# A change to a kernel

A Trainium2 kernel in raw Bass. Each change is traced through the code before it is run; then its result is given, and at the end why.

## The inputs

From the reference program:

~~~python
D_MODEL = 2048
BATCH = 1
SEQ = 256
DEPTH = 4
GRID_W = 64
CTX_LEN = 256
N_MIXERS = 3
EPS = 1e-6
F_GROUPS = 4
M_HEADS = 8
M_DQK = D_MODEL // (2 * M_HEADS)
M_DV = D_MODEL // M_HEADS
M_QK = M_HEADS * M_DQK
M_V = M_HEADS * M_DV
M_CHUNK = 64
M_IN = 2 * M_QK + 3 * M_V + 4 * M_HEADS
A_HEADS = 16
A_KV = 4
A_HD = 128
A_GROUP = A_HEADS // A_KV
A_Q = A_HEADS * A_HD
A_KVW = A_KV * A_HD
A_IN = 2 * A_Q + 2 * A_KVW
A_BLOCK = 128
A_ROT_AXIS = A_HD // 2
ROPE_THETA = 10000.0
N_FNET = (DEPTH + 2) // 3
N_MLSTM = (DEPTH + 1) // 3
N_ATTN = DEPTH // 3
DEPTH_2 = 1
N_HEADS = 16
HEAD_DIM = 64
N_KV = 4
HEADS_PER_KV = N_HEADS // N_KV
ATTN_WIDTH = N_HEADS * HEAD_DIM
KV_WIDTH = N_KV * HEAD_DIM
N_NSA_BRANCHES = 3
CMP_BLOCK = 32
CMP_STRIDE = 16
CMP_HIDDEN = 4 * HEAD_DIM
SEL_BLOCK = 64
N_SEL = 16
N_FORCED_LOCAL = 2
WINDOW = 512
Q_CHUNK = 32
FORCE_BONUS = 1e4
NEG_INF = -1e30
ROPE_THETA_2 = 500000.0
ROPE_DIM = HEAD_DIM // 4
HEAD_OUT_WIDTH = D_MODEL // N_HEADS
def setup_inputs(seed=0):
    out = dict(first_inputs(seed))
    for name, value in second_inputs(seed + 1).items():
        if name != "x":
            out[name + "_2"] = value
    return out
def setup_inputs(seed=0):
    import zlib
    import numpy as np
    out = dict(_drawn_inputs(seed))
    spreads = {}
    factors = {'norm_g': 3.314,
     'mlstm_hn': 8.0,
     'attn_qn': 8.0,
     'attn_kn': 8.0,
     'q_norm_g_2': 8.0,
     'k_norm_cmp_g_2': 8.0,
     'k_norm_slc_g_2': 8.0,
     'k_norm_swa_g_2': 8.0,
     'cmp_pos_emb_k_2': 8.0,
     'cmp_pos_emb_v_2': 6.128,
     'b_router_group_2': 8.0,
     'b_router_expert_2': 5.835}
    for name, (base, spread) in spreads.items():
        noise = np.random.default_rng([zlib.crc32(name.encode()), seed]).standard_normal(out[name].shape)
        drawn = base * np.exp(spread * noise) if base else spread * noise
        out[name] = __import__('jax').numpy.asarray(drawn.astype(out[name].dtype))
    for name, factor in factors.items():
        out[name] = (out[name] * factor).astype(out[name].dtype)
    return out
~~~

## The kernel

This version passes the check below. Parts that the changes do not touch are left out, as marked.

~~~python
import numpy as np
import concourse.bass as bass
from concourse import mybir
from contextlib import ExitStack
F32 = mybir.dt.float32
I32 = mybir.dt.int32
F32R = mybir.dt.float32r
BF16 = mybir.dt.bfloat16
ALU = mybir.AluOpType
ACT = mybir.ActivationFunctionType
AX = mybir.AxisListType.X
EPS = 1e-6
NB = 16
TWO_PI_A = 6.28125
TWO_PI_B = 0.0019350051879882812
TWO_PI_C = float(2 * np.pi - 6.28125 - 0.0019350051879882812)
# ... lines 17 to 24 stand in the diff
class Ledger:
    def __init__(self):
        self.known, self.now = {}, {}
    def up(self, sig, *names):
        sig.n += sig.step
        for name in names:
            self.now.setdefault(name, []).append((sig.sem, sig.n))
        return sig.sem, sig.step
    def at(self, *names):
        return [t for name in names for t in self.known[name]] if self.known else []
# ... lines 35 to 37 left out
    def last(self, sig):
        return [(sig.sem, sig.n)]
class Once:
    def __init__(self, engine):
        self.engine, self.seen = engine, {}
    def wait_ge(self, *tokens):
        for group in tokens:
            for sem, value in group:
                if value > self.seen.get(id(sem), 0):
                    self.seen[id(sem)] = value
                    self.engine.wait_ge(sem, value)
# ... lines 49 to 56 left out
def _program(nc, I, out, stack):
# ... lines 58 to 61 left out
    XD = nc.dram_tensor("xd", (NB, 128, 512), F32, kind="Internal").ap()
# ... lines 63 to 70 left out
    AR = sb("AR", [128, NAR])
    MOD = sb("MOD", [128, 4, 48, 2])
    ADAB = sb("ADAB", [128, 4, 48])
    NG = sb("NG", [128, 4, 16])
    IDN = sb("IDN", [128, 128])
    ONE = sb("ONE", [128, 128])
# ... lines 77 to 80 left out
    mm_done, hi_done, act_done = sig("mm_done"), sig("hi_done"), sig("act_done")
    lo_dve_done, lo_pool_done = sig("lo_dve_done"), sig("lo_pool_done")
    dve_done, ada_done, pool_done = sig("dve_done"), sig("ada_done"), sig("pool_done")
    w_landed = [sig(f"w{i}_landed", 16) for i in range(R)]
    adap_landed = [sig(f"adap{i}_landed", 16) for i in range(4)]
# ... lines 86 to 88 left out
    const_landed = {n: sig(f"const_{n}_landed", 16) for n in (
        "ident", "first", "gains", "c2", "ct0", "ct3", "mlstm", "attn", "masks", "pos", "nsa_c", "who", "w2", "kc",
        "vc", "ks", "kw", "moe")}
    every = [mm_done, hi_done, act_done, lo_dve_done, lo_pool_done, dve_done, ada_done, pool_done,
             x_stored, out_stored, *w_landed, *adap_landed, *adaw_landed, *x_landed, *const_landed.values()]
    L = Ledger()
    place = {}
    plan = {"src": [], "split": [], "raw": {}, "slots": [], "slot": [], "before": {}, "held": {}, "first": {},
            "slot4": {}, "ada": [], "sp": [], "ring": None, "wide": 0, "dve": set(), "done": False, "ready": False}
    SQR = [AR[:, NAR - 512 * (i + 1):NAR - 512 * i] for i in range(2)]
    MOR = [AR[:, NAR - 1024 + 256 * i:NAR - 768 + 256 * i] for i in range(4)]
    RS = AR[:, NAR - 1536:NAR - 1024]
# ... lines 101 to 107 left out
    def carver(end=NAR - 1536):
        at = [0]
        def carve(size, shape=None, **kw):
            at[0] += size
            assert at[0] <= end, at
            ap = AR[:, at[0] - size:at[0]]
            return ap.rearrange(shape, **kw) if shape else ap
        return carve
    cv = carver()
    F_Z = [cv(512) for _ in range(4)]
# ... lines 118 to 124 stand in the diff
    M_O = cv(1024, "p (t n) -> p t n", t=4)
    M_C = cv(512)
    M_HH = cv(1024, "p (t n) -> p t n", t=4)
    M_P = [cv(1536) for _ in range(2)]
# ... lines 129 to 193 left out
    def F_ORDER():
        gates = [(kind, n) for n in range(NB) for kind in ("gate", "mul")]
# ... lines 196 to 202 left out
    def mod(tag, part, j):
        return ("mod", 0, part, j // 4) if tag == 0 and part < 2 else ("mod", tag, part)
# ... lines 205 to 213 left out
        return plan["slot"][p] if plan["slot"] else 0
    c2 = SML[:, 0:32]
    S2 = c2.rearrange("p (k v) -> p k v", v=2)
# ... lines 217 to 223 stand in the diff
        turn = {"acc": 0, "wrk": 0}
        kept = []
        def bank(b, job):
# ... lines 227 to 231 left out
        def acc(job, keep=False):
            turn["acc"] += 1
            if kept == [(turn["acc"] - 1) % 4]:
                turn["acc"] += 1
            if keep:
                kept[:] = [(turn["acc"] - 1) % 4]
            return bank((turn["acc"] - 1) % 4, job)
# ... lines 239 to 256 left out
        def project(job, sources, n, rhs, ready):
            ps = acc(job)
            numbers = weights(job, sources)
            K = 8 * len(numbers)
            for q, s in enumerate(numbers):
# ... lines 262 to 271 left out
                i.then_inc(*L.up(mm_done, ("used", s), *([("full", job)] if c == K - 1 else [])))
# ... lines 273 to 275 left out
        def tproject(job, sources, tag, cols):
            tbs = range(cols[0] // 128, cols[1] // 128)
            banks = [acc((*job, tb)) for tb in tbs]
            for q, s in enumerate(weights(job, [p for src in sources for p in halves(src)])):
# ... lines 280 to 282 left out
                for tb, ps in zip(tbs, banks):
                    t = slice(128 * tb, 128 * tb + 128)
# ... lines 285 to 287 left out
                        e.matmul(ps[:], HH_[:, c, t], wh[:, k, :], start=c == 0, stop=False)
                        e.matmul(ps[:], HH_[:, c, t], wl[:, k, :], start=False, stop=False)
                        i = e.matmul(ps[:], HL_[:, c, t], wh[:, k, :], start=False, stop=c == 15)
# ... lines 291 to 296 stand in the diff
                w.wait_ge(L.at(("sq", tag, k)))
                i = e.matmul(ps[:, 0:n], ONE[:], SQR[k % 2][:, 0:n], start=False, stop=k == 15)
            i.then_inc(*L.up(mm_done, ("full", ("stat", tag))))
        def outproject(src, tag, cols, sq=None):
# ... lines 301 to 304 left out
            if sq:
                statistics(tag, sq[1] - sq[0])
        def adap(c, pieces):
            for m in pieces:
                wa = ADAP[m % 4].rearrange("p (k n) -> p k n", k=2)
                ps = wrk(("adr", c)) if m == 0 else place[("adr", c)]
                w.wait_ge(L.at(("adap", 8 * c + m)))
                for k in range(2):
                    i = e.matmul(ps[0:2, :], S2[:, 2 * m + k, :], wa[:, k, :], start=m + k == 0, stop=m == 7 and k == 1)
                i.then_inc(*L.up(mm_done, ("adap_used", 8 * c + m), *([("full", ("adr", c))] if m == 7 else [])))
        def adap_turn(c):
            ps = wrk(("adt", c))
            w.wait_ge(L.at(("adrow", c)))
# ... lines 318 to 323 stand in the diff
                ps = (acc if q % 2 else wrk)(("sc", v, q))
                for k in range(4):
                    i = e.matmul(ps[:, 128 * k:128 * k + 128], S2[:, 4 * q + k, v:v + 1].to_broadcast([128, 128]),
                                 IDN[:], start=True, stop=True)
                i.then_inc(*L.up(mm_done, ("full", ("sc", v, q))))
        def fnet(tag, jj, cols):
            a0, b0 = cols
            tbs = list(range(a0 // 128, b0 // 128))
            def dft(g):
                banks = [acc(("dft", tag, g, tb)) for tb in tbs]
                for q, s in enumerate(weights(("dft", tag), halves(I["dft_d"]) if g == 0 else [])):
# ... lines 335 to 337 left out
                    for tb, ps in zip(tbs, banks):
                        t = slice(128 * tb, 128 * tb + 128)
# ... lines 340 to 345 left out
                    i.then_inc(*L.up(mm_done, ("full", ("dft", tag, g, q)), *([("used", s)] if g == 3 else [])))
            def mix(g):
                w.wait_ge(L.at(("ab", tag, g), f"ct{tag}"))
                pairs = list(enumerate(zip(tbs[0::2], tbs[1::2])))
                for i in range(2):
                    ps = wrk(("mix", tag, g, i))
                    for s, blocks in pairs:
                        for at, n, part in ((0, 129, 0), (129, 127, 1)):
                            for tc, tb in enumerate(blocks):
                                m = e.matmul(ps[:, 256 * s + at:256 * s + at + n],
                                             f_ab(tag, g, tb)[part][:, 128 * i:128 * i + 128],
                                             F_CT[:, tc, at:at + n], start=tc == 0, stop=tc == 1)
                    m.then_inc(*L.up(mm_done, ("full", ("mix", tag, g, i))))
                ps = wrk(("mid", tag, g))
                for s, blocks in pairs:
                    for tc, tb in enumerate(blocks):
                        m = e.matmul(ps[0:1, 129 * s:129 * s + 129], f_ab(tag, g, tb)[1][:, 0:1], F_CT[:, tc, 0:129],
# ... lines 363 to 390 stand in the diff
                hproject(("q", h), I["m_q"][h], 1)
            def k_(h):
                hproject(("k", h), I["m_k"][h], 1)
# ... lines 394 to 407 left out
            i.then_inc(*L.up(mm_done, ("full", ("gt",))))
            for h in range(8):
                qk = M_QK[h % 2]
                for d in range(2):
# ... lines 412 to 414 left out
                    e.matmul(ps[:], IDN[0:40, row:row + 1].to_broadcast([40, 128]), M_C[0:40, :], start=True,
                             stop=True).then_inc(*L.up(mm_done, ("full", ("cb", h, d))))
                for k in range(4):
# ... lines 418 to 420 left out
                    e.matmul(ps[:, 0:512 - c0], qk[:, 1, 128 * k:128 * k + 128], qk[:, 0, c0:512], start=True,
                             stop=True).then_inc(*L.up(mm_done, ("full", ("S", h, k)), ("qk_used", h)))
                    if k == 0:
                        z_(h, 0)
                    elif k == 1 and h < 7:
                        z_(h, 1)
                    elif k == 2 and h < 7:
                        q_(h + 1)
                    elif k == 3 and h < 7:
                        k_(h + 1)
                for tb in range(4):
                    for d in range(2):
# ... lines 433 to 439 left out
                        i.then_inc(*L.up(mm_done, ("full", ("pv", h, tb, d)), ("p_used", h), ("v_used", h)))
# ... lines 441 to 444 left out
                for b in range(2):
# ... lines 446 to 450 left out
                    i.then_inc(*L.up(mm_done, ("full", ("mt", h, b)), ("hh_used", h)))
        def attn():
            tproject(("av",), I["a_v"], 2, ALL)
            def rope(job, n):
                p1 = wrk(("r1", *job))
                w.wait_ge(L.at(("sq", *job)))
                e.matmul(p1[:, 0:n], ONE[:], A_SQ[:, 0:n], start=True, stop=True).then_inc(
                    *L.up(mm_done, ("full", ("r1", *job))))
                p2 = wrk(("r2", *job))
                w.wait_ge(L.at(("qg", *job), "attn"))
                e.matmul(p2[:, 0:256], A_ROT, A_QG[:, n - 256:n], start=True, stop=True).then_inc(
                    *L.up(mm_done, ("full", ("r2", *job))))
# ... lines 463 to 471 left out
            def scores(h):
                w.wait_ge(L.at(("rope", "aq", h), ("rope", "ak", h // 4)))
                for tb in range(2):
                    ps = wrk(("as", h, tb))
                    e.matmul(ps[:], A_QT[h % 2][:, 128 * tb:128 * tb + 128], A_KT[:, h // 4, :], start=True,
                             stop=True).then_inc(*L.up(mm_done, ("full", ("as", h, tb)), ("qt_used", h)))
            def turn_rows(h):
                for i_ in range(2):
# ... lines 480 to 485 left out
                    i.then_inc(*L.up(mm_done, ("full", ("at", h, i_)), ("pm_used", h)))
            def values(h):
# ... lines 488 to 493 left out
                i.then_inc(*L.up(mm_done, ("full", ("ao", h)), ("pt_used", h)))
# ... lines 495 to 508 left out
        def nsa():
            c = LAT
            def rope(job, n=256):
                p1 = wrk(("r1", *job))
                w.wait_ge(L.at(("sq", *job), "nsa_c"))
# ... lines 514 to 535 left out
            i.then_inc(*L.up(mm_done, ("full", ("gtr",))))
# ... lines 537 to 542 left out
            for i in range(2):
                for hb in range(2):
                    ps = acc(("hid", i, hb))
                    w.wait_ge(L.at(("mv", i)))
                    for half, p in enumerate(weights(("n_w1", i, hb), halves(I["n_w1"][i, hb]), raw=True)):
# ... lines 548 to 552 left out
                        m.then_inc(*L.up(mm_done, ("wfree", p), ("full", ("hid", i, hb)), "mv_used"))
                if i == 0:
# ... lines 555 to 560 left out
                    m.then_inc(*L.up(mm_done, ("full", ("kc2",))))
                else:
# ... lines 563 to 569 left out
                    m.then_inc(*L.up(mm_done, ("full", ("vc2",)), ("w2_used",)))
# ... lines 571 to 574 left out
            def pool_out(n):
# ... lines 576 to 588 left out
                m.then_inc(*L.up(mm_done, ("full", ("po", n)), *([("wfree", p)] if n % 4 == 3 else [])))
# ... lines 590 to 600 left out
            for tb in range(2):
                for par in range(2):
# ... lines 603 to 608 left out
                    m.then_inc(*L.up(mm_done, ("full", ("cs", tb, par))))
                go(2)
            ob = None
            for h in range(16):
# ... lines 613 to 615 left out
                for tb in range(2):
# ... lines 617 to 622 left out
                    m.then_inc(*L.up(mm_done, ("full", ("ns", h, tb))))
# ... lines 624 to 630 left out
                m.then_inc(*L.up(mm_done, ("full", ("na", h))))
# ... lines 632 to 637 left out
                m.then_inc(*L.up(mm_done, ("full", ("nb", h)), ("np_used", h)))
# ... lines 639 to 647 left out
                e.matmul(ob[b:b + 64, 0:256], N_VC[0:15, g, :], N_PT[0:15, 3, :], start=False,
                         stop=True).then_inc(*L.up(mm_done, ("full", ("no", h - h % 2)), ("npt_used", h)))
                if h % 2:
                    kept.clear()
                    for i in range(2):
# ... lines 653 to 655 left out
                        e.matmul(ps[:, 0:256], N_WHO[64 * i:64 * i + 64, blk, :], N_OT[64 * i:64 * i + 64, :],
                                 start=True, stop=True).then_inc(*L.up(mm_done, ("full", ("nh", hh)), ("ot_used", blk)))
# ... lines 658 to 660 left out
        def moe():
# ... lines 662 to 671 left out
            m.then_inc(*L.up(mm_done, ("full", ("rt",))))
# ... lines 673 to 678 left out
            m.then_inc(*L.up(mm_done, ("full", ("ct",))))
            for n in range(32):
                x = n // 2
                if n % 2 == 0:
                    ps = wrk(("sp", x))
                    w.wait_ge(L.at("e_cr"))
                    e.matmul(ps[:, 0:256], IDN[0:16, x:x + 1].to_broadcast([16, 128]), E_CR[0:16, :], start=True,
                             stop=True).then_inc(*L.up(mm_done, ("full", ("sp", x))))
# ... lines 687 to 703 left out
        statistics("fin", 256)
# ... lines 705 to 710 left out
    def scalar_program(e):
# ... lines 712 to 738 left out
        def root(tag, n):
            ps = place[("stat", tag)]
            w.wait_ge(L.at(("full", ("stat", tag))))
            e.activation(RS[:, 0:n], ps[:, 0:n], ACT.Sqrt, bias=EPSC[:], scale=1.0 / 2048).then_inc(
                *L.up(act_done, ("root", tag), ("free", ("stat", tag))))
        def modnorm(tag, before, cols, free):
            root(before, cols[1] - cols[0])
            cut_to(plan["first"][tag] + NP)
            both = len(segments(cols)) == 2
            for j in range(NB):
# ... lines 749 to 756 stand in the diff
                    sh = MOD[:, tag, j, v:v + 1]
                    w.wait_ge(L.at(("mo", tag, m), mod(tag, 0, j)), L.at(*free))
                    e.activation(HH_[:, j, a:b], mo, ACT.Identity, bias=sh, scale=1.0).then_inc(
# ... lines 760 to 764 left out
        def square(tag, n, cols, src_cols=None):
            a, b = cols
            if n >= 2:
                w.wait_ge(L.at(("sum", tag, n - 2)))
            w.wait_ge(L.at(("x", tag, n)))
            e.activation(SQR[n % 2][:, 0:b - a], YT[:, n, a:b], ACT.Square, scale=1.0).then_inc(
                *L.up(act_done, ("sq", tag, n)))
# ... lines 772 to 776 left out
        def outproject(tag, sq, free):
            w.wait_ge(L.at(*free))
            lag = 3 if tag in (0, 1) else 1
            for n in range(NB):
                along(("out", tag, n))
                if n >= lag:
                    square(tag, n - lag, sq)
            for n in range(NB - lag, NB):
                square(tag, n, sq)
# ... lines 786 to 789 left out
        def adap_row(c):
            w.wait_ge(L.at(("full", ("adr", c))))
            if c >= 2:
                w.wait_ge(L.at(("full", ("adt", c - 2))))
            e.activation(ROWS[c % 2], place[("adr", c)][0:2, :], ACT.Copy, scale=1.0).then_inc(
                *L.up(act_done, ("adrow", c), ("free", ("adr", c))))
# ... lines 796 to 814 left out
        for n in range(NB):
            square("x0", n, ALL)
        load_pieces(-1)
        adap_row(0)
        def fnet(tag, before, jj, cols, free):
# ... lines 820 to 822 left out
            for kind, n in F_ORDER():
                if kind == "dft":
                    if tag == 3 or n == 3:
                        transformed(tag, n, tbs)
                elif kind == "mix":
                    for i in range(2):
# ... lines 829 to 832 left out
                            w.wait_ge(L.at(("sd", tag, n - 1, i)))
                        e.activation(F_Q[i][:, 0:ns, 1:128], ps[:, 0:256 * ns].rearrange("p (s t) -> p s t", s=ns)[:, :, 129:256],
                                     ACT.Copy, scale=MSK[:] if i == 0 else 1.0).then_inc(
# ... lines 836 to 843 stand in the diff
                split_y(tag, n, cols, [])
            outproject(tag, cols, [("y", tag, 15)])
        def mlstm():
            modnorm(1, 0, ALL, [("full", ("out", 0, 15))])
            along(("m_g",))
            r = slice(0, 40)
# ... lines 850 to 860 left out
            e.activation(M_E1[r], M_E1[r], ACT.Ln, bias=ONE[r, 0:1], scale=1.0).then_inc(*L.up(act_done, "m_ln"))
# ... lines 862 to 890 left out
            for h in range(8):
# ... lines 892 to 897 left out
                for k in range(4):
                    if k == 0:
                        z_(2 * h)
                    elif k == 1 and h < 7:
                        z_(2 * h + 1)
                    elif k == 2 and h < 7:
                        q_(h + 1)
                    elif k == 3 and h < 7:
# ... lines 906 to 999 left out
        def nsa():
# ... lines 1001 to 1007 left out
            def rope_in(job, src, gain, free, n=256, ends=()):
                w.wait_ge(L.at("nsa_c"), L.at(*free))
                e.activation(N_SQ[:, 0:n], src, ACT.Square, scale=1.0).then_inc(*L.up(act_done, ("sq", *job)))
# ... lines 1011 to 1164 left out
        fnet(0, "x0", 0, ALL, [])
# ... lines 1166 to 1168 left out
        nsa()
        moe()
    def vector_program(e):
# ... lines 1172 to 1178 stand in the diff
            e.tensor_tensor(o, a, b, op).then_inc(*done(*names))
        def ts(o, a, s1, s2, op0, op1, *names):
            e.tensor_scalar(o, a, s1, s2, op0, op1).then_inc(*done(*names))
        def scaled(o, a, s, op, *names):
            e.tensor_scalar(o, a, s, None, op).then_inc(*done(*names))
        def stt(o, a, s, b, op0, op1, *names):
            e.scalar_tensor_tensor(out=o, in0=a, scalar=s, in1=b, op0=op0, op1=op1).then_inc(*done(*names))
# ... lines 1186 to 1189 left out
        def order(*event):
            if not plan["ready"]:
                plan["sp"].append(event)
        def cut_to(n):
            while cut[0] < min(n, len(plan["split"])):
                s = cut[0]
                cut[0] += 1
                order("cut", s)
# ... lines 1198 to 1204 left out
        def ada_block(l, b, sides=(0, 1)):
            for half in sides:
                a = ada[0]
                ada[0] += 1
                k = slice(1024 * half, 1024 * half + 1024)
                if not plan["ready"]:
                    plan["ada"].append(I["ada_w"][l, b, :, k])
                order("ada", a)
                x = ADAW[plan_ada_slot(a)]
                vs = both(l, b)
                w.wait_ge(L.at(("adaw", a)))
                for v in vs:
                    w.wait_ge(L.last(ada_done))
                    o = JUNK[:].bitcast(BF16)[:, 0:1024] if v != vs[-1] else x
                    m = MOD[:, l, b, v:v + 1]
                    e.tensor_tensor_reduce(out=o, in0=x, in1=SCB[:, v, k], scale=1.0, scalar=m if half else 0.0,
                                           op0=ALU.mult, op1=ALU.add, accum_out=m).then_inc(
                        *L.up(ada_done, ("ada_used", a)))
# ... lines 1223 to 1243 stand in the diff
                bg(1)
        def rstd(before, n):
            w.wait_ge(L.at(("root", before)))
# ... lines 1247 to 1255 stand in the diff
            for v in range(2):
                w.wait_ge(L.at(("full", ("adt", g))))
# ... lines 1258 to 1271 stand in the diff
                first_rows(0)
            rstd(before, cols[1] - cols[0])
            cut_to(plan["first"][tag] + NP)
            segs = segments(cols)
            late = []
            def low(m, j, a, b, v):
# ... lines 1278 to 1280 left out
                stt(HL_[:, j, a:b], MOR[m % 4][:, 0:b - a], MOD[:, tag, j, v:v + 1], HHF[:, j, a:b], ALU.add,
                    ALU.subtract, ("h", tag, j), ("hm", tag, m))
            for j in range(NB):
                if tag == 0 and j % 4 == 0:
                    if j:
                        for x in late:
                            low(*x)
                        late.clear()
                        first_rows(j // 4)
                    first_scales(j // 4)
                w.wait_ge(L.at(mod(tag, 1, j)))
                for i, ((a, b), v) in enumerate(segs):
# ... lines 1293 to 1296 left out
                    stt(MOR[m % 4][:, 0:b - a], YT[:, j, a:b], MOD[:, tag, 16 + j, v:v + 1],
# ... lines 1298 to 1303 left out
        def gate(job, dst, tmp, *names):
            w.wait_ge(L.at(("tanh", job)))
            stt(dst, tmp, 1.0, place[job][:, 0:tmp.shape[1]], ALU.add, ALU.mult, ("free", job), *names)
        def split_y(tag, n, cols):
            if n % 3 != 2:
                a, b = cols
                w.wait_ge(L.at(("yh", tag, n)))
                tt(HL_[:, n, a:b], YT[:, n, a:b], HHF[:, n, a:b], ALU.subtract, ("ys", tag, n))
        def square_sum(tag, n):
            w.wait_ge(L.at(("sq", tag, n)), L.last(dve_done))
            if n == 0:
                copy(RA, SQR[0][:, 0:256], ("sum", tag, n))
            else:
                tt(RA, RA, SQR[n % 2][:, 0:256], ALU.add, ("sum", tag, n))
        def outproject(tag, cols):
# ... lines 1319 to 1321 left out
            for n in range(NB):
                job = ("out", tag, n)
                for m in range(0 if n == 0 else n + 2, min(n + 3, NB)):
                    order("reload", tag, m, cols)
                along(job)
                w.wait_ge(L.at(("full", job), ("xr", tag, n)))
                for (a, b), v in segments(cols):
                    if tag == "nsa":
                        g = 0.5
                    else:
                        w.wait_ge(L.at(("mod", tag, 2)))
                        g = MOD[:, tag, 32 + n, v:v + 1]
                    stt(YT[:, n, a:b], place[job][:, a - a0:b - a0], g, YT[:, n, a:b], ALU.mult, ALU.add,
                        ("x", tag, n), ("free", job))
                if n >= 2 and tag in (2, 3, "nsa"):
                    square_sum(tag, n - 2)
# ... lines 1338 to 1344 stand in the diff
        w.wait_ge(L.last(dve_done))
        scaled(c2, SML[:, 32:64], 0.5, ALU.mult, "s2")
        for v in range(2):
            for q in (0, 2):
                w.wait_ge(L.at(("full", ("sc", v, q))))
                copy(SCB[:, v, 512 * q:512 * q + 512], place[("sc", v, q)][:], ("scb", v, q), ("free", ("sc", v, q)))
        w.wait_ge(L.last(dve_done), L.at("const", "first"), L.at(*(("scb", v, q) for v in range(2) for q in (1, 3))))
        def fnet(tag, before, jj, cols):
# ... lines 1353 to 1360 left out
            def apart(g):
                for i in range(2):
# ... lines 1363 to 1365 left out
                    tt(F_SD[i][:, 0, 0:ns, :], even, q, ALU.add)
                    tt(F_SD[i][:, 1, 0:ns, :], even, q, ALU.subtract, ("sd", tag, g, i), ("free", ("mix", tag, g, i)))
                w.wait_ge(L.at(("full", ("mid", tag, g))))
            def mul(n):
# ... lines 1370 to 1375 left out
                tt(y[:, :, 0:129], near, z[:, :, 0:129], ALU.mult, ("y", tag, n))
                tt(y[:, :, 129:256], far[:, :, 127:0:-1], z[:, :, 129:256], ALU.mult, ("y", tag, n))
                if b == 2:
                    w.wait_ge(L.last(dve_done))
                    tt(y[0:1, :, 0:129], mid, z[0:1, :, 0:129], ALU.mult, ("y", tag, n))
                    tt(y[0:1, :, 129:256], mid[:, :, 127:0:-1], z[0:1, :, 129:256], ALU.mult, ("y", tag, n),
                       ("free", ("mid", tag, g)))
            for kind, n in F_ORDER():
# ... lines 1384 to 1404 stand in the diff
        def mlstm():
            modnorm(1, 0, ALL)
            w.wait_ge(L.at("mlstm"))
# ... lines 1408 to 1410 left out
            r = slice(0, 40)
# ... lines 1412 to 1416 left out
            tt(M_LF[r], M_LF[r], M_E1[r], ALU.subtract)
# ... lines 1418 to 1420 left out
            for o, d1, op1 in ((M_CU, M_E1, ALU.add), (M_MX, M_IG, ALU.max)):
                e.tensor_tensor_scan(o[0:8], M_LF[0:8], d1[0:8], 0.0, ALU.add, op1).then_inc(*done())
                e.tensor_tensor_scan(o[32:40, 0:256][:, ::-1], M_LF[32:40, 0:256][:, ::-1],
                                     d1[32:40, 0:256][:, ::-1], 0.0, ALU.add, op1).then_inc(*done())
                w.wait_ge(L.last(dve_done))
                e.tensor_tensor_scan(o[32:40, 256:512][:, ::-1], M_LF[32:40, 256:512][:, ::-1],
                                     d1[32:40, 256:512][:, ::-1], o[32:40, 0:1], ALU.add, op1).then_inc(*done())
                w.wait_ge(L.last(dve_done))
            tt(M_C[r], M_CU[r], M_MX[r], ALU.subtract, "m_c")
            tt(M_IG[r], M_IG[r], M_CU[r], ALU.subtract, "m_a")
            w.wait_ge(L.at(("xst", 0)))
            def z_(n):
                along(("z", n))
                bg(2)
# ... lines 1435 to 1444 left out
            bg(2)
            along(("k", 0))
            bg(4)
# ... lines 1448 to 1451 left out
            for h in range(8):
# ... lines 1453 to 1455 left out
                for k in range(4):
                    c0 = 0 if k < 2 else 256
                    for d in range(2):
                        p = M_P[d][:, M_PC[k]:M_PC[k] + 512 - c0]
                        ts(p, place[("cb", h, d)][:, c0:512], M_ACOL[:, k, 32 * d + h:32 * d + h + 1], 0.0,
                           ALU.add, ALU.min, ("pt", h, k, d), *([("free", ("cb", h, d))] if k == 3 else []))
                for k in range(4):
                    for d in range(2):
# ... lines 1464 to 1466 left out
                        tt(p, p, place[("S", h, k)][:, 0:512 - c0], ALU.mult, ("p", h, k, d), ("free", ("S", h, k)))
                    if k == 0:
                        z_(2 * h)
                    elif k == 1 and h < 7:
                        z_(2 * h + 1)
                    elif k == 2 and h < 7:
                        along(("q", h + 1))
                        bg(2)
                    elif k == 3 and h < 7:
# ... lines 1476 to 1604 left out
        def gainnorm(tag, before, gain, dst, free=()):
# ... lines 1606 to 1807 left out
        def moe():
# ... lines 1809 to 1859 left out
            for n in range(32):
# ... lines 1861 to 1873 left out
                else:
                    tt(YT[:, n - 16, 0:256], g, u, ALU.mult, ("gu", n), ("tg_used", n))
            for n in range(16, 32):
                if n % 3 != 2:
                    w.wait_ge(L.at(("yh", "moe", n)))
                    tt(FL[:, n - 16, :], YT[:, n - 16, 0:256], FHF[:, n - 16, :], ALU.subtract, ("ys", "moe", n))
            for n in range(NB):
                job = ("out", "moe", n)
                order("reload", "moe", n, LAT)
                along(job)
                w.wait_ge(L.at(("full", job), ("xr", "moe", n)))
                stt(YT[:, n, 256:512], place[job][:, 0:256], 0.5, YT[:, n, 256:512], ALU.mult, ALU.add,
                    ("x", "moe", n), ("free", job))
        cut_to(NP - 1)
        fnet(0, "x0", 0, ALL)
# ... lines 1889 to 1893 left out
    def gpsimd_program(e):
# ... lines 1895 to 1912 left out
        def square_sum(tag, n, width):
            r = (RS if width == 512 else RA)[:, 0:width]
            w.wait_ge(L.at(("sq", tag, n)), L.last(pool_done))
            if n == 0:
                e.tensor_copy(r, SQR[0][:, 0:width]).then_inc(*done(("sum", tag, n)))
            else:
                e.tensor_tensor(r, r, SQR[n % 2][:, 0:width], ALU.add).then_inc(*done(("sum", tag, n)))
# ... lines 1920 to 1933 left out
        def outproject(tag, sq):
            for n in range(NB):
                along(("out", tag, n))
                if n >= 3 and sq == 512:
                    square_sum(tag, n - 3, sq)
            if sq == 512:
                square_sum(tag, 13, sq)
        load("ident", (IDN[:], "ident"))
        e.memset(ONE[:], 1.0).then_inc(*done("const"))
        e.memset(EPSC[:], EPS).then_inc(*done("const"))
        load("first", (ADAB[:], "ada_b"), (NG[:], "norm_g"))
        e.memset(MSK[:], 1.0).then_inc(*done())
        w.wait_ge(L.last(pool_done))
# ... lines 1947 to 1954 stand in the diff
                if kind == "dft":
                    if n == 0:
                        cut_to(plan[("dft", tag)][0] + NP)
                elif kind == "gate":
                    along(("gate", tag, n))
                elif kind == "split":
# ... lines 1961 to 1965 left out
        def mlstm():
# ... lines 1967 to 1969 left out
            def vo(h):
                along(("vo", h))
                w.wait_ge(L.at(("oe", h)))
                e.tensor_scalar(M_O[:], M_O[:], 0.5, 0.5, ALU.mult, ALU.add).then_inc(*done(("oe2", h)))
# ... lines 1974 to 1976 left out
            for h in range(8):
# ... lines 1978 to 1986 left out
                for k in range(4):
                    if k == 0:
                        along(("z", 2 * h))
                    elif k == 1 and h < 7:
                        along(("z", 2 * h + 1))
                    elif k == 2 and h < 7:
                        along(("q", h + 1))
                    elif k == 3 and h < 7:
# ... lines 1995 to 2025 left out
        def nsa():
# ... lines 2027 to 2067 left out
            def pool(n):
# ... lines 2069 to 2072 left out
                for i in range(n // 2 + 1):
                    nxt = (a, b)[i % 2]
                    w.wait_ge(L.last(pool_done))
                    e.tensor_tensor(nxt[:, 16:272], cur[:, 16:272], cur[:, 16 - k:272 - k], ALU.add).then_inc(
# ... lines 2077 to 2084 left out
            def go(n):
                for _ in range(n):
                    if fill:
                        kind, *x = fill.pop(0)
                        if kind == "merge":
                            along(("n_m", x[1], x[0]))
                        elif kind == "pool":
# ... lines 2092 to 2123 left out
        load("ct3", (F_CT, "dft_t"))
# ... lines 2125 to 2127 left out
    def sync_program(e):
        w = Once(e)
        at = [plan["split"][plan["first"][3]], 0]
# ... lines 2131 to 2142 left out
        def load_ada(limit):
            while at[1] < min(limit, len(plan["ada"])):
                a = at[1]
                at[1] += 1
                if plan_ada_before(a) is not None:
                    w.wait_ge(L.at(("ada_used", plan_ada_before(a))))
                s = plan_ada_slot(a)
                e.dma_start(ADAW[s], plan["ada"][a]).then_inc(*L.up(adaw_landed[s], ("adaw", a)))
        e.dma_start(c2, I["c2"]).then_inc(*L.up(const_landed["c2"], "c2"))
        def load_adap(m):
            if m >= 4:
                w.wait_ge(L.at(("adap_used", m - 4)))
            e.dma_start(ADAP[m % 4], I["ada_p"][m]).then_inc(*L.up(adap_landed[m % 4], ("adap", m)))
        for q in range(4):
            for n in range(4 * q, 4 * q + 4):
                e.dma_start(YT[:, n, :], I["xt"][n]).then_inc(
# ... lines 2159 to 2167 stand in the diff
                p = plan["split"][x[0]]
                passed.update(("wfree", q) for q in range(p + 1))
                load_pieces()
            elif kind == "ada":
# ... lines 2172 to 2177 stand in the diff
                tag, n, (a, b) = x
                w.wait_ge(L.at(("h", "moe", n) if tag == "moe" else ("ys", tag, n)))
                if old[tag] is not None:
                    w.wait_ge(L.at(("xst", old[tag])))
# ... lines 2182 to 2192 left out
    def plan_ada_slot(a):
        return a % 4 if a < NINIT else a % 2
    def plan_ada_before(a):
        if a < 4:
            return None
        return a - 4 if a < NINIT + 2 else a - 2
    def N_FILL():
        order = []
        for n in range(8):
            order += [("merge", 2 * n, 0), ("merge", 2 * n + 1, 0), ("pool", n)]
        for n in range(NB):
            order += [("merge", n, 1), ("out", n)]
        return order
    def place_pieces():
# ... lines 2207 to 2215 left out
        for p, ring in enumerate(plan["slots"]):
            s = min(ring, key=lambda x: (newest.get(x, -1), x))
            if s == 4 and p >= moe_first and here[4] < nsa_first:
                plan["before"][p] = ("npt_used", 15)
            elif s in here:
                plan["before"][p] = ("wfree", here[s])
            else:
                plan["before"][p] = ("ada_used", NADA - 5 + s) if s > 2 else None
            here[s], newest[s] = p, plan["held"].get(p, p)
# ... lines 2225 to 2248 left out
def _wide(w):
    return _blocks(np.concatenate([w, np.zeros((w.shape[0], 128 - w.shape[1]), w.dtype)], 1))[0]
def _rows(w, kk=4):
    k, m = w.shape
    return np.ascontiguousarray(w.reshape(k // 128 // kk, kk, 128, m).transpose(0, 2, 1, 3)).reshape(
        k // 128 // kk, 128, kk * m)
# ... lines 2255 to 2257 left out
def _fourier_order():
    one = np.concatenate([np.arange(256), [256], 511 - np.arange(255)])
    return np.concatenate([512 * g + one for g in range(4)])
def _constants():
    C = {}
    f = np.float32
    C["ident"] = np.eye(128, dtype=f)
# ... lines 2265 to 2267 left out
    cd = np.concatenate([cosd, sind], 1).reshape(4, 128, 512).transpose(1, 0, 2).reshape(128, 2048)
# ... lines 2269 to 2272 left out
    m = np.concatenate([ct[:, 0:129], st[:, 1:128]], 1).reshape(2, 128, 256).transpose(1, 0, 2)
# ... lines 2274 to 2282 left out
    ang = np.concatenate([rr[:, None] * freqs, cc[:, None] * freqs], -1)
# ... lines 2284 to 2305 left out
    full = np.zeros((128, 128))
    C["masks"] = np.concatenate([full, low, full, low, low, low], 1).astype(f)
    C["idx4"] = np.broadcast_to(np.array([4.0, 3.0, 2.0, 1.0], f), (128, 4)).copy()
    return {k: np.ascontiguousarray(v) for k, v in C.items()}
def layout(x, c, ctx, c_ctx, ada_w, ada_b, norm_g, fnet_w_gate, fnet_w_out, mlstm_w_in,
# ... lines 2311 to 2315 left out
           w_expert_gate_2, w_expert_up_2, w_expert_down_2):
    A = _constants()
    con = np.ascontiguousarray
# ... lines 2319 to 2325 stand in the diff
    o = _fourier_order()
    A["f_gate"] = np.stack([_blocks(w[:, o]) for w in fnet_w_gate])
    A["f_out"] = np.stack([_blocks(w[o]) for w in fnet_w_out])
# ... lines 2329 to 2332 left out
    A["m_vo"] = np.stack([_rows(np.concatenate([v[:, 256 * h:256 * h + 256],
# ... lines 2334 to 2337 left out
    for at, src in ((0, 0), (64, 8), (32, 16), (96, 24)):
# ... lines 2339 to 2348 left out
    A["a_v"] = _rows(w[:, 2560:3072])
# ... lines 2350 to 2352 left out
    A["gains"] = con(np.concatenate([_col(final_g), _col(attn_norm_g_2[0]), _col(ffn_norm_g_2[0])], 1))
    w = w_in_2[0]
    at = [0]
# ... lines 2356 to 2362 left out
    A["n_v"] = _rows(np.concatenate([vs, vw], 1))
# ... lines 2364 to 2366 left out
    two = lambda v_: np.concatenate([v_, v_])
# ... lines 2368 to 2374 left out
    A["w2"] = con(np.concatenate([k2[0], k2[0], k2[1], k2[1], v2[0], v2[1]], 1))
# ... lines 2376 to 2381 left out
    A["r_w"] = _wide(np.concatenate([w_router_group_2[0], w_router_expert_2[0]], 1))
# ... lines 2383 to 2390 left out
def kernel(**inputs):
# ... lines 2392 to 2395 left out
    aps = {k: nc.dram_tensor(k, a.shape, mybir.dt.from_np(a.dtype), kind="ExternalInput").ap()
# ... lines 2397 to 2402 left out
~~~

## The check

Each version is built for the chip and then run in the instruction-level simulator with its race detector on. The run must end, and the outputs must be finite and agree with the reference within bounds. A version can fail by a data race, a semaphore race, a deadlock, NaN or inf, wrong values, a read of memory that it has not written, or a refusal by the build. The simulator fills memory that was never written with NaN and refuses most reads of bytes that still belong to an earlier tile.

## Change 1, to the kernel above

~~~diff
--- before.py
+++ after.py
@@ -17,8 +17,8 @@
 PI_F = 3.1415925
 NAR = 10768
 R, NP = 5, 3
-NINIT = 24
-NADA = NINIT + 320
+NINIT = 32
+NADA = NINIT + 304
 class Sig:
     def __init__(self, sem, step=1):
         self.sem, self.step, self.n = sem, step, 0
@@ -118,7 +118,7 @@
     F_TMP = [cv(512) for _ in range(2)]
     F_SD = [cv(516, "p (c s n) -> p c s n", c=2, s=2) for _ in range(2)]
     F_Q = [cv(258, "p (s n) -> p s n", s=2) for _ in range(2)]
-    F_CT = AR[:, 7168:7680].rearrange("p (c n) -> p c n", c=2)
+    F_CT = AR[:, 6668:7180].rearrange("p (c n) -> p c n", c=2)
     cv = carver()
     M_QK = [cv(1024, "p (a n) -> p a n", a=2) for _ in range(2)]
     M_V = cv(4 * 257, "p (t n) -> p t n", t=4)
@@ -217,7 +217,8 @@
     SCF = MC
     ADAP = [AR[:, 1024 * i:1024 * i + 1024] for i in range(4)]
     ADAW = [WR[:, 3, :], WR[:, 4, :], AR[:, 4096:5120], AR[:, 5120:6144]]
-    ROWS = [AR[0:2, 6144 + 512 * i:6656 + 512 * i] for i in range(2)]
+    ADAL = [AR[:, 4620:5644], AR[:, 5644:6668], AR[:, 7180:8204]]
+    ROWS = [AR[0:2, 8204 + 512 * i:8716 + 512 * i] for i in range(2)]
     def tensor_program(e):
         w = Once(e)
         held = {}
@@ -291,6 +292,12 @@
                 i.then_inc(*L.up(mm_done, ("used", s), *([("full", job)] if q == 7 else [])))
         def statistics(tag, n):
             ps = wrk(("stat", tag))
+            if tag == "x0":
+                for k in range(NB):
+                    w.wait_ge(L.at(("sq", tag, k)))
+                    e.matmul(ps[:], ONE[:], SQR[k % 2], start=k == 0, stop=k == 15).then_inc(
+                        *L.up(mm_done, ("sum", tag, k), *([("full", ("stat", tag))] if k == 15 else [])))
+                return
             w.wait_ge(L.at(("sum", tag, 13)))
             e.matmul(ps[:, 0:n], ONE[:], (RS if n == 512 else RA)[:, 0:n], start=True, stop=False)
             for k in (14, 15):
@@ -318,6 +325,16 @@
             for b in range(4):
                 i = e.transpose(ps[:, 2 * b:2 * b + 2], ROWS[c % 2][:, 128 * b:128 * b + 128], IDN[0:2, 0:2])
             i.then_inc(*L.up(mm_done, ("full", ("adt", c))))
+        def later(m):
+            c, m8 = 4 + m // 8, m % 8
+            ps = place[("adr", c)] if m8 else acc(("adr", c), keep=True)
+            wa = ADAL[m % 3].rearrange("p (k n) -> p k n", k=2)
+            w.wait_ge(L.at(("adap", 32 + m)))
+            for k in range(2):
+                i = e.matmul(ps[0:2, :], S2[:, 2 * m8 + k, :], wa[:, k, :], start=m8 + k == 0, stop=m8 == 7 and k == 1)
+            i.then_inc(*L.up(mm_done, ("adap_used", 32 + m), *([("full", ("adr", c))] if m8 == 7 else [])))
+            if m8 == 7:
+                kept.clear()
         w.wait_ge(L.at("ident"), L.at("s2"))
         for v in range(2):
             for q in range(4):
@@ -363,28 +380,31 @@
                                      start=tc == 0, stop=tc == 1)
                 m.then_inc(*L.up(mm_done, ("full", ("mid", tag, g))))
             if tag == 0:
+                statistics("x0", 512)
                 adap(0, range(8))
-                statistics("x0", 512)
                 for c in range(1, 4):
                     adap(c, range(1))
                     adap_turn(c - 1)
                     adap(c, range(1, 5))
                     dft(c - 1)
                     adap(c, range(5, 8))
-                adap(4, range(1))
                 adap_turn(3)
-                adap(4, range(1, 8))
-                adap_turn(4)
             for kind, n in F_ORDER():
                 if kind == "dft":
                     if tag == 3 or n == 3:
                         dft(n)
                 elif kind == "gate":
                     hproject(("gate", tag, n), I["f_gate"][jj, n], tag, cols)
+                    if tag == 0:
+                        later(n)
+                        if n == 8:
+                            adap_turn(4)
                     if tag == 3:
                         plan["ring"] = (0, 1, 2, 3, 4)
                 elif kind == "mix":
                     mix(n)
+                    if tag == 0 and n == 3:
+                        adap_turn(5)
         def mlstm():
             hproject(("m_g",), I["m_g"], 1)
             def q_(h):
@@ -749,8 +769,6 @@
                 if tag == 0 and j % 4 == 0 and j:
                     transformed(0, j // 4 - 1, range(4))
                     adap_row(j // 4)
-                    if j == 12:
-                        adap_row(4)
                 for i, ((a, b), v) in enumerate(segments(cols)):
                     m = len(segments(cols)) * j + i
                     mo = MOR[m % 4][:, 0:b - a]
@@ -836,8 +854,12 @@
                             *L.up(act_done, ("odd", tag, n, i)))
                 elif kind == "gate":
                     along(("gate", tag, n))
+                    if tag == 0 and n == 8:
+                        adap_row(4)
                     gate(("gate", tag, n), b0 - a0, F_TMP[n % 2], [("gated", tag, n - 2)] if n >= 2 else [])
                 elif kind == "split":
+                    if tag == 0:
+                        adap_row(5)
                     for m in range(n):
                         split_y(tag, m, cols, [("full", ("gate", tag, 15))])
             for n in range(12, NB):
@@ -1172,7 +1194,7 @@
         w = Once(e)
         cut, ada = [0], [0]
         todo = [(l, part, b, half) for l in range(4) for part in range(3) for b in range(16) for half in range(2)
-                if l or part == 2]
+                if (l or part == 2) and not (l == 1 and part == 1 and b >= 8)]
         def done(*names):
             return L.up(dve_done, *names)
         def tt(o, a, b, op, *names):
@@ -1223,21 +1245,22 @@
         def both(l, b):
             return (0, 1) if l < 2 or l == 2 and b < 32 else (0,)
         def ada_finish(l, part):
-            p = slice(16 * part, 16 * part + 16)
+            n = 8 if (l, part) == (1, 1) else 16
+            p = slice(16 * part, 16 * part + n)
             for v in both(l, p.start):
                 m = MOD[:, l, p, v]
                 w.wait_ge(L.last(ada_done))
                 e.tensor_tensor(m, m, ADAB[:, l, p], ALU.add).then_inc(*L.up(ada_done, ("mod", l, part)))
                 if part == 1:
                     w.wait_ge(L.last(ada_done))
-                    e.scalar_tensor_tensor(out=m, in0=m, scalar=1.0, in1=NG[:, l, :], op0=ALU.add,
+                    e.scalar_tensor_tensor(out=m, in0=m, scalar=1.0, in1=NG[:, l, 0:n], op0=ALU.add,
                                            op1=ALU.mult).then_inc(*L.up(ada_done, ("mod", l, part)))
         def bg(n):
             for _ in range(n):
                 if todo:
                     l, part, b, half = todo.pop(0)
                     ada_block(l, 16 * part + b, [half])
-                    if b == 15 and half:
+                    if half and b == (7 if (l, part) == (1, 1) else 15):
                         ada_finish(l, part)
         def settle(l, part):
             while todo and todo[0][0:2] <= (l, part):
@@ -1247,9 +1270,8 @@
             recip(RS[:, 0:n], RS[:, 0:n])
             w.wait_ge(L.last(dve_done))
         def first_rows(g):
-            if g < 3:
-                for b in range(4 * g, 4 * g + 4):
-                    ada_block(0, 16 + b)
+            for b in range(4 * g, 4 * g + 4):
+                ada_block(0, 16 + b)
         def first_scales(g):
             p = slice(4 * g, 4 * g + 4)
             q = slice(16 + 4 * g, 20 + 4 * g)
@@ -1258,14 +1280,18 @@
                 tt(MOD[:, 0, p, v], place[("adt", g)][:, v:8:2], ADAB[:, 0, p], ALU.add, ("mod", 0, 0, g),
                    ("free", ("adt", g)))
                 m = MOD[:, 0, q, v]
-                if g == 3:
-                    w.wait_ge(L.at(("full", ("adt", 4))))
-                    tt(m, place[("adt", 4)][:, v:8:2], ADAB[:, 0, q], ALU.add, ("free", ("adt", 4)))
-                else:
-                    w.wait_ge(L.last(ada_done))
-                    tt(m, m, ADAB[:, 0, q], ALU.add)
+                w.wait_ge(L.last(ada_done))
+                tt(m, m, ADAB[:, 0, q], ALU.add)
                 w.wait_ge(L.last(dve_done))
                 stt(m, m, 1.0, NG[:, 0, p], ALU.add, ALU.mult, ("mod", 0, 1, g))
+        def later_scales(g):
+            c = g + 2
+            w.wait_ge(L.at(("full", ("adt", c))))
+            for v in range(2):
+                m = MOD[:, 1, 16 + 4 * g:20 + 4 * g, v]
+                tt(m, place[("adt", c)][:, v:8:2], ADAB[:, 1, 16 + 4 * g:20 + 4 * g], ALU.add, ("free", ("adt", c)))
+                w.wait_ge(L.last(dve_done))
+                stt(m, m, 1.0, NG[:, 1, 4 * g:4 * g + 4], ALU.add, ALU.mult, ("mod", 1, 1))
         def modnorm(tag, before, cols):
             settle(tag, 1 if tag < 3 else 2)
             if tag == 0:
@@ -1338,7 +1364,7 @@
                 if n:
                     order("store", tag, n - 1, cols)
                 if n < 14:
-                    bg({0: 3, 1: 2, 2: 2}.get(tag, 0))
+                    bg({0: 2, 1: 2, 2: 2}.get(tag, 0))
             order("store", tag, NB - 1, cols)
         w.wait_ge(L.at("tc2", "c2"))
         stt(SML[:, 32:64], SML[:, 32:64], 1.0, c2, ALU.add, ALU.mult)
@@ -1384,21 +1410,30 @@
                 if kind == "dft":
                     if n == 0:
                         cut_to(plan[("dft", tag)][0] + NP)
+                    if tag == 0 and n == 3:
+                        order("later", 0)
+                        order("later", 1)
                     if n == 3:
                         bg(2)
                 elif kind == "gate":
+                    if tag == 0 and n < 14:
+                        order("later", n + 2)
                     along(("gate", tag, n))
                     bg(3)
                     w.wait_ge(L.last(dve_done))
                     gate(("gate", tag, n), F_Z[n % 4][:, 0:b0 - a0], F_TMP[n % 2][:, 0:b0 - a0], ("gated", tag, n))
+                    if tag == 0 and n == 9:
+                        later_scales(2)
                 elif kind == "split":
                     for m in range(n):
                         split_y(tag, m, cols)
                 elif kind == "mul":
                     mul(n)
+                    if tag == 0 and n == 15:
+                        later_scales(3)
                 else:
                     apart(n)
-                    bg(2)
+                    bg(1)
             for n in range(12, NB):
                 split_y(tag, n, cols)
             outproject(tag, cols)
@@ -1947,8 +1982,6 @@
         e.memset(MSK[0:1, :], 0.0).then_inc(*done("const"))
         load("gains", (GN, "gains"))
         load("ct0", (F_CT, "dft_t"))
-        for n in range(14):
-            square_sum("x0", n, 512)
         def fnet(tag, cols):
             modnorm(tag, cols)
             for kind, n in F_ORDER():
@@ -2159,9 +2192,9 @@
                     *L.up(x_landed[q], *(("x", "x0", k) for k in range(4 * q, 4 * q + 4))))
             load_adap(q)
             load_ada(q + 1)
-        for m in range(4, 40):
+        for m in range(4, 32):
             load_adap(m)
-            load_ada(min(m + 1, NINIT))
+            load_ada(m + 1)
         old = {0: None, 1: 0, 2: 1, 3: 2, "fin": 3, "nsa": "fin", "moe": "nsa"}
         for kind, *x in plan["sp"]:
             if kind == "cut":
@@ -2172,6 +2205,10 @@
                 passed.add(("ada_used", x[0]))
                 load_ada(x[0] + (5 if x[0] < NINIT - 2 else 3))
                 load_pieces()
+            elif kind == "later":
+                m = x[0]
+                w.wait_ge(L.at(("adap_used", 29 + m)) if m > 2 else L.at(("ada_used", NINIT - 1), ("ada_used", NINIT - 2)))
+                e.dma_start(ADAL[m % 3], I["ada_p"][32 + m]).then_inc(*L.up(adap_landed[m % 3], ("adap", 32 + m)))
             elif kind == "pass":
                 passed.add(x[0])
             elif kind == "reload":
@@ -2319,7 +2356,8 @@
     xt = np.concatenate([ctx[0], x[0]], 0)
     A["xt"] = con(xt.T.reshape(16, 128, 512))
     A["ada_w"] = con(ada_w.transpose(0, 2, 1).reshape(4, 48, 128, 2048))
-    A["ada_p"] = np.concatenate([_rows(ada_w[0][:, n:n + 512], 2) for n in (0, 512, 1024, 1536, 3584)])
+    A["ada_p"] = np.concatenate([_rows(ada_w[l][:, n:n + 512], 2) for l, n in (
+        (0, 0), (0, 512), (0, 1024), (0, 1536), (1, 3072), (1, 3584))])
     A["c2"] = con(np.stack([c[0], c_ctx]).reshape(2, 16, 128).transpose(2, 1, 0).reshape(128, 32))
     A["ada_b"] = _col(ada_b)
     A["norm_g"] = _col(norm_g)
~~~

### Trace

1. Hunks in order.
- NINIT 24→32, NADA to NINIT+304.
- F_CT moves from AR 7168 to 6668..7180.
- ADAL (three 1024-wide buffers) is new, and ROWS moves to 8204.
- `statistics("x0")` becomes 16 matmuls over SQR, publishing ("sum","x0",k) on mm_done.
- `later(m)` runs 16 streamed pieces into a kept acc bank.
- `statistics` is issued before `adap(0)`, and adap(4) is replaced by later/adap_turn(4), (5).
- Scalar: adap_row(4) moves to gate 8 and adap_row(5) to the split.
- Vector: todo drops l=1, part 1, b>=8; ada_finish is shortened; first_rows covers g=3; later_scales is new; bg counts change.
- Pool loses the x0 square_sum.
- Sync: the initial loop ends at 32, and "later" events write ADAL and increment `adap_landed[m % 3]`.
- Layout: ada_p has six groups.

2. Counts. First blocks: 16·2 = 32 = NINIT. todo: layer 0 part 2 gives 32, layers 1..3 give 288, less 8·2 = 16, hence 304. Total 336. `_rows(...,2)` on 2048 rows gives 8 pieces per group, so 48 pieces; later uses 32..47. Layer 1 part 1 is columns 2048..4095, and b=8 starts at 3072, matching (1,3072),(1,3584). Constants agree.

3. AR ranges. F_Z 0..2048, F_TMP to 3072, F_SD to 4104, F_Q to 4620. ADAL[0] is 4620..5644, [1] is 5644..6668, F_CT 6668..7180, ADAL[2] 7180..8204, ROWS 8204..9228; the carve limit is 10768-1536 = 9232. These are disjoint. ADAP ends at 4096. ADAW[2], [3] are 4096..6144 and overlap ADAL[0], [1] as well as F_SD. Last users in slots 2 and 3 are a=30 and 31; sync waits exactly ("ada_used",31) and ("ada_used",30). Buffer reuse is ordered. The waits guarding load("ct3") are in left-out lines.

4. Could the initial loads deadlock? Adap m is followed by ada a=m, which waits ada_used(m-4). first_scales(1) needs adt 1, issued after piece 16, which follows the load of a=15 waiting on 11; first_rows(1) consumes 8..15 first. For g=3, piece 31 follows a=30, waiting on 26, which first_rows(3) consumes without needing adt 3. dft(2) needs columns 8..11, whose low halves run before first_rows(3). No cycle.

5. PSUM wrk turns: after four sc jobs, stat takes turn 0, adr0 1, adr1 2, adt0 3, adr2 0, adt1 1, adr3 2, adt2 3, adt3 0. adr2 needs stat freed by `root`, which scalar runs straight after adap_row(0); adr0 precedes it on tensor. This ordering is sound. The later accumulator is kept by `acc(..., keep=True)`, and kept is cleared at m8 == 7; other acc jobs step over it.

6. later groups: c=4 takes m 0..7, its row copy is at scalar gate 8, and adap_turn(4) comes after later(8). later(8) starts adr5 in its own acc bank. later_scales(2) at vector gate 9 waits for adt 4. Order ("later", n+2) is issued before gate n, so piece 10 precedes gate 8. m=3 waits adap_used 32, published by later(0). The last is m=15 at n=13, waiting 44. The chain advances.

7. Who orders the reads of ONE and EPSC? The removed pool block carried the chain const → pool sum → tensor → root. New tensor waits are ident, s2, the bank and ("sq","x0",k). `load("ident")` precedes `e.memset(ONE[:], 1.0)`, so ident does not imply the memset. Vector waits "const" only after the SCB copies that free the sc banks. Scalar's `root` has no const wait of its own. Whether scalar waits for const in its left-out prelude, or tensor before its fnet call, cannot be seen. This stays a possible data race, undecided.

8. Semaphores of the later loads. Old pieces use `adap_landed[m % 4]`, each preceded by a wait on adap_used(m-4), so one DMA per semaphore is in flight. Pieces 0,4,..,28 put eight increments on adap_landed[0]: piece 28's token is 128. ("later",0) increments adap_landed[0] to 144. Likewise piece 29 and later 1 share semaphore 1, and piece 30 and later 2 share semaphore 2.

9. Is the increment of later 0 ordered after tensor's wait for 128? Sync's last adap wait is adap_used(27), from load_adap(31). For m<=2 the new branch waits only on ada_used 31 and 30. Does ada_used(31) imply the wait for piece 28? first_rows(3) runs before first_scales(3). Before it, vector needed adt 2, which tensor issued right after piece 24, and scalar's columns 8..11, which follow dft(1). Tensor reaches piece 28 later, in `adap(3, range(1, 5))`; dft(2) follows that, and only scalar's j=12 `transformed` depends on dft(2). Loading a=31 adds ada_used(27), behind the adap_used(27) of load_adap(31). The order("later",0) call is a planning record, not a vector increment. Printed events before it are ada and cut; the exact wait for cuts is left out, but cuts of the first pieces concern weight splits.

10. So, unless another wait orders them, tensor's wait for 128 on semaphore 0 may coexist with the increments of both piece 28 and later 0. The Trainium skill's DMA page says two DMAs in flight sharing one semaphore can satisfy a count before the first has landed, and same-queue issue does not order completion. Pieces 29 and 30 may have the same gap; at m=3 adap_used(32) would close it.

11. Remaining places. WR slots 3 and 4: NADA-2 = 334 is slot 0, NADA-1 = 335 slot 1, matching NADA-5+s. Square n waits sum n-2 from mm_done, which covers the last matmul read of that SQR. MOR overlaps SQR; the first MOR write follows rstd, whose root follows k=15. Operand shapes of the new matmuls, [128,2] by [128,512] fp32 into one bank, are legal.

12. Weighing: layout, counts and loop progress hold. Pieces 28..30 share semaphores with later 0..2, likely without an ordering wait. The const ordering is a second possible fault that rests on unseen lines. The forecast is a semaphore race, with a data race on ONE or EPSC as the alternative.

Verdict before the run: it fails with a semaphore race (chance of passing: 32 in 100).

### Result

The version failed with a data race.

~~~text
RaceCondition: Single-core race (core 0)
READ(ONE) without proper synchronization with prior op WRITE(ONE) which is Pool instruction #6, but this READ is only synchronized with Pool instructions through #4.
Prior Instruction I-32266 :  PL Memset out=[dt.float32@ONE_set:[[128, 128], [1, 128]]] mode=Const constant=1065353216  update:S[pool_done]++1
Current Instruction I-88 :  PE Matmult wait:S[act_done]>=6 out=[dt.float32@PS4_set:[[512, 128], [1, 512]]] in=[dt.float32@AR_set+10256:[[10768, 128], [1, 512]], dt.float32@ONE_set:[[128, 128], [1, 128]]] start_tensor_calc=True stop_tensor_calc=False tile_size=(128, 128) tile_position=(0, 0)  update:S[mm_done]++1
~~~

## Trying a fix

Step 7: Matmult I-88 waits only for act_done>=6, so it reads ONE while synchronized through Pool #4; the memset is #6. Waiting for const before the sums also covers EPSC, since root follows them. Steps 8 to 10's semaphore gap needs adap_used 28 to 30 before later 0 to 2.

~~~diff
--- before.py
+++ after.py
@@ -294,4 +294,5 @@
             ps = wrk(("stat", tag))
             if tag == "x0":
+                w.wait_ge(L.at("const"))
                 for k in range(NB):
                     w.wait_ge(L.at(("sq", tag, k)))
@@ -2208,5 +2209,6 @@
             elif kind == "later":
                 m = x[0]
-                w.wait_ge(L.at(("adap_used", 29 + m)) if m > 2 else L.at(("ada_used", NINIT - 1), ("ada_used", NINIT - 2)))
+                w.wait_ge(L.at(("adap_used", 29 + m)) if m > 2 else
+                          L.at(("adap_used", 28 + m), ("ada_used", NINIT - 1), ("ada_used", NINIT - 2)))
                 e.dma_start(ADAL[m % 3], I["ada_p"][32 + m]).then_inc(*L.up(adap_landed[m % 3], ("adap", 32 + m)))
             elif kind == "pass":
~~~

The Pool memsets need nothing from the tensor engine, so the const wait adds no cycle and orders ONE directly and EPSC through root. Pieces 28 to 30 are consumed before the gates and need no later load, so the added sync waits should also end. The remaining risk is a fault in left-out orderings, such as MSK, the moved buffers or the position of the mix and split events, which the first race hid. Chance of passing: 77 in 100.

The patched version passed the check.

The run confirms that the const wait cures the reported race; the patched version was not run on a chip. That the semaphore gap "needs" adap_used 28 to 30 is too strict, and no run tested that hunk alone. An increment is also safe when it is ordered after the increments that the wait counts, so a wait on sync for the landing of pieces 28 to 30 would close such a gap as well. The hunk gives up loading later 0 and 1 before pieces 28 and 29 are used.

## Why change 1 failed

Before the change, the token `("sum", tag, 13)` came from Pool after its memsets in program order, so tensor's one wait covered both the sums and `ONE`. Taking the sums from `mm_done` removed that cover.

The deciding rule is in the Trainium skill's overview page: engines run independently, and only semaphores order them. On a chip the order would be equally missing. The early memset would likely win in time, but nothing guarantees it (not run).

The trace in hindsight. Step 7 reached the cause and then closed it as "undecided", and step 12 ranked it below the semaphore race. The removed Pool loop was the only printed order between the memset and this matmul, which sufficed for a strong forecast. Only an unseen wait could have rescued the read, and step 7 let that possibility leave the question undecided.

Steps 8 to 10 claimed that pieces 28 to 30 and later 0 to 2 race on `adap_landed`. The counts 128 and 144 are right, but no run reported such a race. The patched version adds waits there together with the const wait, so its pass does not show whether the gap was real. Step 9 noted that the wait for cuts is left out, yet step 10 concluded from the printed events alone. That part of the forecast needed the same reserve that step 7 gave to the const wait.

To carry over. When a change removes a producer on one engine, list what else its completion token covered, such as constants that the engine had set earlier. Then check that each remaining reader is ordered after that write, by its own wait or by a chain of waits through other engines.
